# A change to a kernel

A Trainium2 kernel in Tile for eight cores. Each change is traced through the code before it is run; then its result is given, and at the end why.

## The inputs

From the reference program:

~~~python
D_MODEL = 1024
BATCH = 1
SEQ = 2048
DEPTH = 1
CHUNK = 64
Q_BLOCK = 128
MIX_WIDTH = D_MODEL
DIFF_WIDTH = MIX_WIDTH // 2
HGRN_WIDTH = MIX_WIDTH - DIFF_WIDTH
DIFF_HEAD_DIM = 64
DIFF_HEADS = DIFF_WIDTH // (2 * DIFF_HEAD_DIM)
HGRN_EXPAND = 128
HGRN_HEADS = HGRN_WIDTH // HGRN_EXPAND
HGRN_DK = HGRN_EXPAND
HGRN_DV = HGRN_WIDTH // HGRN_HEADS
D_FF = ((8 * D_MODEL + 3 * 256 - 1) // (3 * 256)) * 256
NORM_EPS = 1e-6
IN_WIDTHS = (
    2 * DIFF_HEADS * DIFF_HEAD_DIM,
    2 * DIFF_HEADS * DIFF_HEAD_DIM,
    DIFF_HEADS * 2 * DIFF_HEAD_DIM,
    HGRN_HEADS * HGRN_DK,
    HGRN_HEADS * HGRN_DK,
    HGRN_HEADS * HGRN_DV,
    HGRN_HEADS * HGRN_DV,
)
D_IN = sum(IN_WIDTHS)
SPLIT_POINTS = tuple(int(v) for v in np.cumsum(IN_WIDTHS)[:-1])
kernel_name = "hymba_diffattn_hgrn2_trunk"
_drawn_inputs = setup_float32
def setup_float32(seed: int = 0) -> dict:
    key = jax.random.key(0)
    ks = jax.random.split(key, 17)
    def normal(k, shape, scale):
        return jax.random.normal(k, shape, jnp.float32) * scale
    return {
        "x": normal(ks[0], (BATCH, SEQ, D_MODEL), 1.0),
        "attn_norm_g": 1.0 + normal(ks[1], (DEPTH, D_MODEL), 0.02),
        "w_in": normal(ks[2], (DEPTH, D_MODEL, D_IN), D_MODEL ** -0.5),
        "q_norm_g": 1.0 + normal(ks[3], (DEPTH, DIFF_HEAD_DIM), 0.02),
        "k_norm_g": 1.0 + normal(ks[4], (DEPTH, DIFF_HEAD_DIM), 0.02),
        "lambda_q1": normal(ks[5], (DEPTH, DIFF_HEAD_DIM), 0.1),
        "lambda_k1": normal(ks[6], (DEPTH, DIFF_HEAD_DIM), 0.1),
        "lambda_q2": normal(ks[7], (DEPTH, DIFF_HEAD_DIM), 0.1),
        "lambda_k2": normal(ks[8], (DEPTH, DIFF_HEAD_DIM), 0.1),
        "subln_g": 1.0 + normal(ks[9], (DEPTH, 2 * DIFF_HEAD_DIM), 0.02),
        "lower_bounds": normal(ks[10], (DEPTH, HGRN_HEADS * HGRN_DK), 0.1),
        "hgrn_norm_g": 1.0 + normal(ks[11], (DEPTH, HGRN_DV), 0.02),
        "w_out": normal(ks[12], (DEPTH, MIX_WIDTH, D_MODEL), MIX_WIDTH ** -0.5),
        "ffn_norm_g": 1.0 + normal(ks[13], (DEPTH, D_MODEL), 0.02),
        "w_gate": normal(ks[14], (DEPTH, D_MODEL, D_FF), D_MODEL ** -0.5),
        "w_up": normal(ks[15], (DEPTH, D_MODEL, D_FF), D_MODEL ** -0.5),
        "w_down": normal(ks[16], (DEPTH, D_FF, D_MODEL), D_FF ** -0.5),
    }
def setup_float32(seed=0):
    import zlib
    import numpy as np
    out = dict(_drawn_inputs(seed))
    spreads = {}
    factors = {'q_norm_g': 4.432,
     'k_norm_g': 5.52,
     'lambda_q1': 8.0,
     'lambda_k2': 2.952,
     'subln_g': 4.934,
     'hgrn_norm_g': 6.869,
     'ffn_norm_g': 4.325}
    for name, (base, spread) in spreads.items():
        noise = np.random.default_rng([zlib.crc32(name.encode()), seed]).standard_normal(out[name].shape)
        drawn = base * np.exp(spread * noise) if base else spread * noise
        out[name] = __import__('jax').numpy.asarray(drawn.astype(out[name].dtype))
    for name, factor in factors.items():
        out[name] = (out[name] * factor).astype(out[name].dtype)
    return out
def setup_inputs():
    return {k: jnp.asarray(v).astype(jnp.bfloat16) for k, v in setup_float32(0).items()}
~~~

## The kernel

This version passes the check below. Parts that the changes do not touch are left out, as marked.

~~~python
import math
import numpy as np
import ml_dtypes
from concourse import mybir
import concourse.bass as bass
AF = mybir.ActivationFunctionType
ALU = mybir.AluOpType
AX = mybir.AxisListType
BF = mybir.dt.bfloat16
F16 = mybir.dt.float16
F32 = mybir.dt.float32
U16 = mybir.dt.uint16
EPS = 1e-6
BIG = 30000.0
GROUPS = [list(range(8))]
READY = (7.9, 8.8, 16.0)
def input_shard_spec():
    return {"x": (None, ("core_a", "core_b", "hbm"), None)}
def _tables():
    s = np.arange(128)[:, None]
    t = np.arange(128)[None, :]
    def level(m):
        return (s // (2 * m) == t // (2 * m)) & (s % (2 * m) < m) & (t % (2 * m) >= m)
# ... lines 24 to 50 left out
class _Op:
    def __init__(self, eng, cost, fn, deps, prio, alloc, free):
        self.eng, self.cost, self.fn, self.deps, self.prio = eng, cost, fn, deps, prio
        self.alloc, self.free, self.start, self.end, self.on = alloc, free, None, None, None
        self.root, self.bank = self, None
class _Plan:
    LAT = {"PE": 0.2, "ACT": 0.13, "DVE": 0.13, "POOL": 0.15, "EXT": 0.0}
    def __init__(self, limits, banks):
        self.ops, self.limits, self.idle = [], limits, list(banks)
    def op(self, eng, cost, fn, deps=(), prio=0.0, alloc=None, free=None):
        if isinstance(eng, str):
            eng, cost = (eng,), (cost,)
        o = _Op(eng, cost, fn, [d for d in deps if d is not None], prio, alloc, free)
        self.ops.append(o)
        return o
    def run(self, avail):
# ... lines 67 to 71 left out
        while todo:
            for r in sorted([r for r in releases if r[0] <= t], key=lambda r: r[0]):
                releases.remove(r)
                used[r[1].alloc] -= 1
                self.idle.append(r[1].bank)
            horizon = []
            progressed = False
            for o in todo:
# ... lines 80 to 84 left out
                for e, c in zip(o.eng, o.cost):
# ... lines 86 to 89 left out
                    else:
                        horizon.append(at)
                if best is None:
                    continue
# ... lines 94 to 97 left out
                if o.alloc:
                    used[o.alloc] += 1
                    o.bank = self.idle.pop(0)
                for f in o.free or ():
                    releases.append((o.end + 0.1, f))
                todo.remove(o)
                done.append(o)
                progressed = True
                break
# ... lines 107 to 113 left out
def kernel(tc, ins, outs):
    nc = tc.nc
    out = outs[0]
    T = {k: nc.inline_tensor(v, name="tab_" + k) for k, v in _tables().items()}
    W_WO, W_WG, W_R1, W_T, W_R3, W_M = 0, 16384, 61440, 106496, 118784, 163840
    A_X, A_HT = W_M, W_M + 4096
    A_KA, A_QA, A_VA = W_M + 8192, W_M + 16384, W_M + 20480
    A_Z = W_M + 24640 + 32
    A_Z = (A_Z + 31) // 32 * 32
    A_MIX = A_HT
    with (
        tc.tile_pool(name="const", bufs=1) as cp,
        tc.tile_pool(name="small", bufs=4) as sp,
        tc.tile_pool(name="map", bufs=1) as mp,
        tc.tile_pool(name="ps", bufs=1, space=bass.MemoryType.PSUM) as pp,
    ):
        def psum(i, shape, dt=F32):
            return pp.tile(shape, dt, name=f"bank{i}", offset=i * 2048)
        def dep(inst, on):
            tc.add_manual_dep(inst.ins, on.ins.name, mybir.DependencyInfo(mybir.DependencyClass.Sync, mybir.DependencyReason.DATA),
                              reason="queue order")
        def behind(inst, on):
            tc.add_manual_dep(inst.ins, on.ins.name, mybir.DependencyInfo(mybir.DependencyClass.NoSync, mybir.DependencyReason.DATA),
                              reason="issue order")
        def at(shape, dt, off, name):
            return mp.tile(shape, dt, name=name, offset=off)
        chain = []
        def wload(dst, src, after=None):
            d = nc.sync.dma_start(out=dst, in_=src)
            if len(chain) >= 3:
                dep(d, chain[-3])
            if after is not None:
                dep(d, after)
            chain.append(d)
        onesb = cp.tile([128, 128], BF, name="onesb")
        nc.vector.memset(onesb[:], 1.0)
        zb = cp.tile([128, 512], BF, name="zb")
# ... lines 151 to 154 left out
        xt = at([128, 2, 1024], BF, A_X, "xt")
        xd = ins["x"][0].rearrange("(t p) d -> p t d", p=128)
        nc.sync.dma_start(out=xt[:, 0], in_=xd[:, 0])
        nc.sync.dma_start(out=xt[:, 1], in_=xd[:, 1])
        nc.scalar.preload_act_table_set("natural_log_exp_and_others")
        def cload(name, shape, dt, src, eng=None):
            t = cp.tile(shape, dt, name=name)
            (eng or nc.gpsimd).dma_start(out=t[:], in_=src)
            return t
        idh = cload("idh", [128, 128], F16, T["idh"][:], nc.scalar)
        ag = cload("ag", [128, 8], BF, ins["attn_norm_g"][0].rearrange("(k p) -> p k", p=128), nc.scalar)
        wid = ins["w_in"][0].rearrange("(k p) e -> p k e", p=128)
        NQ, NK, NV, NQR, NF, NI, NG = range(7)
        slot = {}
        place = {NK: 5, NQ: 6, NV: 0, NF: 1, NQR: 2, NG: 3, NI: 4}
        order = [NK, NQ, NV, NQR, NG, NF, NI]
        def win_load(n, after=None):
            for hf in range(2):
                wload(slot[n][:, hf * 4:hf * 4 + 4], wid[:, hf * 4:hf * 4 + 4, n * 512:(n + 1) * 512], after=after if hf == 0 else None)
        for n in order:
            slot[n] = at([128, 8, 512], BF, W_R1 + place[n] * 8192, f"win{n}")
            if n in (NK, NQ, NV, NQR):
                win_load(n)
        KA = at([128, 2, 2048], F16, A_KA, "KA")
        QA = at([128, 2, 1024], F16, A_QA, "QA")
        pk = cload("pk", [128, 1024], U16, T["pk"][:], nc.scalar)
        blk, idb, nidh, m0 = (pk[:, i * 128:(i + 1) * 128].bitcast(d) for i, d in enumerate([BF, BF, F16, BF]))
        mk = pk[:, 512:1024].rearrange("p (l n) -> p l n", l=4)
        qg = cp.tile([128, 1], BF, name="qg")
        kg = cp.tile([128, 1], BF, name="kg")
        for g, n in ((kg, "k_norm_g"), (qg, "q_norm_g")):
            for j in range(2):
                nc.gpsimd.dma_start(out=g[j * 64:j * 64 + 64, :], in_=ins[n][0].rearrange("(p o) -> p o", o=1))
        lamv = cp.tile([128, 4, 64], BF, name="lamv")
        for i, n in enumerate(["lambda_q1", "lambda_q2", "lambda_k1", "lambda_k2"]):
            nc.gpsimd.dma_start(out=lamv[:, i], in_=ins[n][0:1, :].to_broadcast([128, 64]))
        sg = cload("sg", [128, 1], BF, ins["subln_g"][0].rearrange("(p o) -> p o", o=1))
        hg = cload("hg", [128, 1], BF, ins["hgrn_norm_g"][0].rearrange("(p o) -> p o", o=1))
        fg = cload("fg", [128, 8], BF, ins["ffn_norm_g"][0].rearrange("(k p) -> p k", p=128))
        pid = nc.gpsimd.partition_id()
        wt = cp.tile([128, 72], F32, name="wt")
        nc.gpsimd.dma_start(out=wt[:], in_=T["wt"][bass.ds(pid, 1), :].to_broadcast([128, 72]))
        VA = at([128, 16, 130], BF, A_VA, "VA")
        eps64 = cp.tile([128, 1], F32, name="eps64")
        nc.vector.memset(eps64[:], 64 * EPS)
        eps = cp.tile([128, 1], F32, name="eps")
        nc.vector.memset(eps[:], EPS)
        scm = cp.tile([128, 4, 256], BF, name="scm")
        nc.gpsimd.memset(scm[:], 1.0)
        nc.gpsimd.memset(scm[:, :, 0:1], 0.0)
        agf = cp.tile([128, 8], F32, name="agf")
        nc.scalar.copy(agf[:], ag[:])
        hT = at([128, 8, 256], F16, A_HT, "hT")
        for t in range(2):
            junk = at([128, 1024], BF, W_R3 + t * 2048, f"junk{t}")
            xn = at([128, 1024], F16, W_R3 + 4096 + t * 2048, f"xn{t}")
            ss = sp.tile([128, 1], F32, name="ss")
            nc.scalar.activation(junk[:], xt[:, t], AF.Square, accum_out=ss[:])
            ln = sp.tile([128, 1], F32, name="ln")
            nc.scalar.activation(ln[:], ss[:], AF.Ln, scale=1.0 / 1024, bias=eps[:])
            rs = sp.tile([128, 1], F32, name="rs")
            nc.scalar.activation(rs[:], ln[:], AF.Exp, scale=-0.5)
            nc.vector.tensor_scalar(xn[:], xt[:, t], rs[:], None, op0=ALU.mult)
            pt = psum(1 + t, [128, 8, 128], F16)
            for k in range(8):
# ... lines 220 to 225 left out
        kgf = cp.tile([128, 1], F32, name="kgf")
        qgf = cp.tile([128, 1], F32, name="qgf")
        with tc.issue_after(hev.ins):
# ... lines 229 to 231 left out
            nc.vector.memset(KA[64:128], 0.0)
        nc.gpsimd.dma_start(out=KA[64:81], in_=T["ka"][bass.ds(pid, 1)].rearrange("o r j n -> (o r) j n"))
        nc.gpsimd.dma_start(out=QA[64:81], in_=T["qa"][:])
        ET = mybir.EngineType
        order_guard = tc.manual_schedule(engines={ET.PE, ET.Activation, ET.DVE, ET.Pool})
        order_guard.__enter__()
        R = W_R3
        mixT = at([128, 8, 256], BF, A_MIX, "mixT")
        bc = at([128, 4, 256], F32, R, "bc")
        kh = at([128, 4, 256], BF, R + 20480, "kh")
        qh = at([128, 4, 256], BF, R + 22528, "qh")
        gT = at([128, 4, 256], BF, R + 24576, "gT")
        vh = at([128, 2, 512], BF, R + 26624, "vh")
        fa = at([128, 4, 256], F32, R + 28672, "fa")
        fb = at([128, 4, 256], F32, R + 32768, "fb")
        def fl(t):
            return t[:].rearrange("p a b -> p (a b)")
        sc0 = at([128, 4, 256], BF, R + 14336, "sc0")
        sc1 = at([128, 4, 128], BF, R + 16384, "sc1")
        odT = at([128, 8, 128], BF, W_T + 8192, "odT")
        plan = _Plan(dict(s1=3, s2=3, po=2, pj=4, hg=2, mm=2, wo=4), [0, 3, 4, 5, 6, 7, 1, 2])
        X = plan.op
        B = {}
        now = [None]
        def bank(key, shape, dt=F32):
            B[key] = psum(now[0].bank, shape, dt)
            return B[key]
        corder = [7, 0, 6, 1, 5, 2, 4, 3]
        LEAD = 14
        def qcol(c):
            return slice(c * 128, (c + 1) * 128)
        ksrc = at([128, 8, 256], F16, A_Z, "ksrc")
        qsrc = at([128, 8, 128], F16, A_Z + 4096, "qsrc")
        vsrc = at([128, 8, 2, 130], BF, A_Z + 6144, "vsrc")
        nlam = cp.tile([128, 1], F32, name="nlam")
        sgf = cp.tile([128, 1], F32, name="sgf")
        hgf = cp.tile([128, 1], F32, name="hgf")
        lam_init = 0.8 - 0.6 * math.exp(-0.3 * 0)
        h_in = [X("EXT", READY[t], lambda e: None) for t in range(2)]
        c_in = X("EXT", READY[2], lambda e: None)
        ones_ = X("POOL", 0.06, lambda e: nc.gpsimd.memset(vsrc[:, :, :, 128:130], 1.0), [], -20000)
        def kproj(half, t):
            def fn(e):
                ps = bank((NK, half), [128, 2, 256]) if t == 0 else B[NK, half]
                tk = slice(t * 128, (t + 1) * 128)
                for m in range(2):
                    c = (half * 2 + m) * 128
                    for k in range(8):
                        nc.tensor.matmul(ps[:, m, tk], slot[NK][:, k, c:c + 128], hT[:, k, tk], start=(k == 0), stop=(k == 7))
            return fn
        def qk_norm(n, half, src, prio):
            o = W_R3 + 8192 + half * 6144
            key = (n, half)
            def sqf(e):
                B["nsq", n, half] = at([128, 2, 256], BF, o, f"sq{n}{half}")
                nc.scalar.activation(B["nsq", n, half][:], B[key][:], AF.Square)
            def p2f(e):
                p2 = bank(("np2", n, half), [128, 512])
                nc.tensor.matmul(p2[:], blk, B["nsq", n, half][:].rearrange("p a b -> p (a b)"), start=True, stop=True)
            def lnf(e):
                rt = B["nrt", n, half] = at([128, 2, 256], F32, o + 2048, f"rt{n}{half}")
                sc_, bi = (1.0 / 64, eps) if n == NK else (1.0, eps64)
                nc.scalar.activation(rt[:].rearrange("p a b -> p (a b)"), B["np2", n, half][:], AF.Ln, scale=sc_, bias=bi[:])
            def exf(e):
                nc.scalar.activation(B["nrt", n, half][:], B["nrt", n, half][:], AF.Exp, scale=-0.5)
            def outf(e):
                hs = slice(half * 2, half * 2 + 2)
                if n == NK:
                    dst, g = ksrc[:].rearrange("p (h r) n -> p h r n", r=2)[:, hs, 0], kgf
                else:
                    dst, g = qsrc[:].rearrange("p (h r) n -> p h (r n)", r=2)[:, hs], qgf
                nc.vector.scalar_tensor_tensor(dst, B[key][:], g[:], B["nrt", n, half][:], op0=ALU.mult, op1=ALU.mult)
            a_ = X("ACT", 0.48, sqf, [src], prio)
            b_ = X("PE", 0.27, p2f, [a_], prio, alloc="mm")
            c_ = X("ACT", 0.57, lnf, [b_], prio, free=[b_])
            d_ = X("ACT", 0.52, exf, [c_], prio)
            e_ = X("DVE", 0.67, outf, [d_], prio, free=[src.root])
            nrm.append(d_)
            if n == NQ:
                return e_
            kv = ksrc[:].rearrange("p (h r) n -> p h r n", r=2)
            hs = slice(half * 2, half * 2 + 2)
            return X("DVE", 0.2, lambda e: nc.vector.tensor_copy(kv[:, hs, 1], kv[:, hs, 0]), [e_], prio)
        nrm = []
        k0_ = [X("PE", 1.05, kproj(h_, 0), [h_in[0]], -30000 + h_, alloc="pj") for h_ in range(2)]
        k1_ = [X("PE", 1.05, kproj(h_, 1), [h_in[1], k0_[h_]], -29900 + h_) for h_ in range(2)]
        for h_ in range(2):
            k1_[h_].root = k0_[h_]
        kd = [qk_norm(NK, h_, k1_[h_], -32000 + h_) for h_ in range(2)]
        xg = {}
        def ksend(e):
            xg["cm"] = tc.collective(replica_groups=GROUPS, shared_outs=[KA[0:64], QA[0:64], VA[:]], sems=3)
            xg["cc"] = cc = xg["cm"].__enter__()
            xg["k"] = sum(cc.remote_dma_broadcast_einops(KA[0:64, j].rearrange("p (r n) -> p r n", r=8), ksrc[j * 64:j * 64 + 64],
                                                         remote_sem=cc.sems[0], rearrange="R p S n -> S p R n") for j in range(2))
            win_load(NG, cc.last_trigger)
        def qsend(e):
            cc = xg["cc"]
            xg["q"] = sum(cc.remote_dma_broadcast_einops(QA[0:64, j].rearrange("p (r n) -> p r n", r=8), qsrc[j * 64:j * 64 + 64],
                                                         remote_sem=cc.sems[1], rearrange="R p S n -> S p R n") for j in range(2))
            win_load(NF, cc.last_trigger)
        def vsendf(e):
            cc = xg["cc"]
            xg["v"] = cc.remote_dma_broadcast_einops(VA[:].rearrange("p (r j) n -> p r (j n)", r=8), vsrc[:].rearrange("p s j n -> p s (j n)"),
                                                     remote_sem=cc.sems[2], rearrange="R p S n -> S p R n")
            win_load(NI, cc.last_trigger)
            wod = ins["w_out"][0].rearrange("(k p) e -> p k e", p=128)
            for k in range(0, 8, 2):
                wload(wo[:, k:k + 2], wod[:, k:k + 2], after=None)
        def waitx(e):
            cc = xg["cc"]
            cc.wait_inc(cc.sems[0], xg["k"], acquire=[KA[0:64]])
            cc.wait_inc(cc.sems[1], xg["q"], acquire=[QA[0:64]])
        def waitv(e):
            cc = xg["cc"]
            cc.wait_inc(cc.sems[2], xg["v"], acquire=[VA[:]])
            xg["cm"].__exit__(None, None, None)
        ks_ = X("POOL", 0.1, ksend, kd, -32000)
        def proj_t(n, half, prio):
            key = (n, half)
            prev = None
            for q in range(4):
                def fn(e, q=q):
                    ps = bank(key, [128, 2, 256]) if q == 0 else B[key]
                    m = q // 2
                    c = (half * 2 + m) * 128
                    for k in range(q % 2 * 4, q % 2 * 4 + 4):
                        nc.tensor.matmul(ps[:, m], slot[n][:, k, c:c + 128], hT[:, k], start=(k == 0), stop=(k == 7))
                last, prev = prev, X("PE", 0.525, fn, [prev], prio, alloc="pj" if q == 0 else None)
                prev.root = last.root if last else prev
            return prev
        qd = [qk_norm(NQ, h_, proj_t(NQ, h_, -28000 + h_), -31000 + h_) for h_ in range(2)]
        qs_ = X("POOL", 0.1, qsend, qd + [ks_], -31000)
        def lamf(e):
            lp = sp.tile([128, 2, 64], F32, name="lp", bufs=1)
            nc.vector.tensor_mul(lp[:], lamv[:, 0:2], lamv[:, 2:4])
            xg["ls"] = sp.tile([128, 2], F32, name="ls")
            nc.vector.reduce_sum(xg["ls"][:], lp[:], axis=AX.X)
            nc.vector.tensor_scalar(sgf[:], sg[:], 1.0 - lam_init, None, op0=ALU.mult)
            nc.vector.tensor_copy(hgf[:], hg[:])
        def lef(e):
            xg["le"] = sp.tile([128, 2], F32, name="le")
            nc.scalar.activation(xg["le"][:], xg["ls"][:], AF.Exp)
        l1_ = X("DVE", 0.55, lamf, [c_in], -25000)
        l2_ = X("ACT", 0.1, lef, [l1_], -25000)
        l3_ = X("DVE", 0.07, lambda e: nc.vector.scalar_tensor_tensor(
            nlam[:], xg["le"][:, 1:2], -lam_init, xg["le"][:, 0:1], op0=ALU.add, op1=ALU.subtract), [l2_], -25000)
        def proj_n(n, t, prio):
            pv_ = None
            for q in range(4):
                def fn(e, q=q):
                    ps = bank((n, t), [128, 512]) if q == 0 else B[n, t]
                    for k in range(q * 2, q * 2 + 2):
                        nc.tensor.matmul(ps[:], hT[:, k, t * 128:(t + 1) * 128], slot[n][:, k], start=(k == 0), stop=(k == 7))
                last, pv_ = pv_, X("PE", 0.526, fn, [pv_], prio, alloc="pj" if q == 0 else None)
                pv_.root = last.root if last else pv_
            return pv_
        vv = vsrc[:].rearrange("p (h r) j n -> p h r j n", r=2)
        vd = []
        for t in range(2):
            p = proj_n(NV, t, -27000 + t)
            a_ = X(("DVE", "ACT"), (0.6, 0.5), lambda e, t=t: (e.copy if e is nc.scalar else e.tensor_copy)(
                vv[:, :, 0, t, 0:128], B[NV, t][:].rearrange("p (h n) -> p h n", h=4)), [p], -30000, free=[p.root])
            vd.append(X("DVE", 0.2, lambda e, t=t: nc.vector.tensor_copy(vv[:, :, 1, t, 0:128], vv[:, :, 0, t, 0:128]), [a_], -30000))
        vs_ = X("POOL", 0.1, vsendf, vd + [qs_, ones_], -30000)
        qa_fly = X("EXT", 4.0, lambda e: None, [qs_])
        va_fly = X("EXT", 4.0, lambda e: None, [vs_])
        qa_in = X("POOL", 0.1, waitx, [qa_fly, vs_], -20000)
        va_in = X("POOL", 0.1, waitv, [va_fly, qa_in], -20000)
        ka_in = qa_in
        prev = l2_
        qh_, g_ = [], []
        for n, dst, lst in ((NQR, qh, qh_), (NG, gT, g_)):
            for half in range(2):
                p = proj_t(n, half, -9000 + half if n == NQR else -8900 + half)
                prev = X("ACT", 0.48 + (1.3 if not qh_ else 0), lambda e, n=n, dst=dst, half=half: nc.scalar.activation(
                    dst[:, half * 2:half * 2 + 2], B[n, half][:], AF.Silu), [p, prev] + nrm, -9000, free=[p.root])
                lst.append(prev)
        tbl = X("ACT", 1.3, lambda e: nc.scalar.preload_act_table_set("natural_log_exp_and_others"), [prev], -9000)
        fbs, bcs, fas = [], [], []
        for half in range(2):
            hs = slice(half * 2, half * 2 + 2)
            p = proj_t(NF, half, -3000 + half)
            c_ = X("DVE", 0.6, lambda e, half=half, hs=hs: nc.vector.tensor_scalar_max(fa[:, hs], B[NF, half][:], -16.0), [p], -9000, free=[p.root])
            e_ = X("ACT", 0.48, lambda e, hs=hs: nc.scalar.activation(fb[:, hs], fa[:, hs], AF.Exp, scale=-1.0), [c_, tbl], -9000)
            l_ = X("ACT", 0.48, lambda e, hs=hs: nc.scalar.activation(fb[:, hs], fb[:, hs], AF.Ln, bias=1.0), [e_], -9000)
            bcs.append(X("DVE", 1.1, lambda e, hs=hs: nc.vector.tensor_tensor_scan(
                bc[:, hs].rearrange("p a b -> p (a b)"), scm[:, hs].rearrange("p a b -> p (a b)"),
                fb[:, hs].rearrange("p a b -> p (a b)"), 0.0, op0=ALU.mult, op1=ALU.add), [l_], -9000))
            fas.append(X("POOL", 1.22, lambda e, hs=hs: nc.gpsimd.tensor_add(fa[:, hs], fa[:, hs], fb[:, hs]), [l_], -9000))
        zs = X("POOL", 0.9, lambda e: [nc.gpsimd.memset(z, 0.0) for z in (sc0[:, :, 0:128], sc1[:])], kd + qd, -8000)
        def dlf(e):
            B["Dl"] = at([128, 4, 256], F32, R + 32768, "Dl")
            e.tensor_sub(B["Dl"][:], bc[:], bc[:, :, 255:256].to_broadcast([128, 4, 256]))
        El = at([128, 4, 256], BF, A_Z, "El")
        kl = at([128, 4, 256], BF, W_T + 10240, "kl")
        kt = at([128, 2, 4, 128], BF, W_T + 5120, "kt")
        dl_ = X(("DVE", "POOL"), (1.14, 2.3), dlf, bcs + fas, -8500)
        kh_ = X("ACT", 0.95, lambda e: nc.scalar.activation(kh[:], fa[:], AF.Exp, scale=-1.0), fas, -8500)
        el_ = X("ACT", 0.95, lambda e: nc.scalar.activation(El[:], B["Dl"][:], AF.Exp), [dl_], -8500)
        vh_ = []
        for t in range(2):
            pv_ = proj_n(NI, t, -2500 + t)
            vh_.append(X(("ACT", "DVE"), (0.48, 0.6), lambda e, t=t: (e.copy if e is nc.scalar else e.tensor_copy)(vh[:, t], B[NI, t][:]), [pv_], -4000, free=[pv_.root]))
        s2n = [(c, k0, j) for c in corder for k0 in range(0, 2 * c + 2, 4) for j in range(2)]
        at_unit = {}
        for n, u in enumerate(s2n):
            at_unit.setdefault(u[0], n)
        qa_ok = {}
        n1 = 0
        mh_hist = []
        for c in corder:
            n = 256 * (c + 1)
            parts = (n + 511) // 512
            pr1 = 10.0 * (n1 - LEAD) if n1 >= 0 else 0
            mpl, mh = [], []
            red = []
            for pi in range(parts):
                for j in range(2):
                    k0 = pi * 512
                    kn = min(512, n - k0)
                    def mmf(e, c=c, j=j, k0=k0, kn=kn):
                        S = bank(("s1", c, j, k0), [128, 512])
                        nc.tensor.matmul(S[:, 0:kn], QA[:, j, qcol(c)], KA[:, j, k0:k0 + kn], start=True, stop=True)
                    def rdf(e, c=c, j=j, k0=k0, kn=kn, pi=pi, mp=mpl):
                        if not mp:
                            mp.append(sp.tile([128, 2, 4], F32, name="mpt"))
                        nc.vector.reduce_max(mp[0][:, j, pi:pi + 1], B["s1", c, j, k0][:, 0:kn], axis=AX.X)
                    pr_ = 10.0 * (n1 - LEAD) if n1 >= LEAD else -3500 + n1
                    n1 += 1
                    m_ = X("PE", 0.263 * kn / 512, mmf, [ka_in, qa_in], pr_, alloc="s1")
                    red.append(X("DVE", 0.065 + 0.533 * kn / 512, rdf, [m_], pr_, free=[m_]))
            def mhf(e, mp=mpl, mh=mh, parts=parts):
                mh.append(sp.tile([128, 2], F16, name="mh"))
                nc.vector.reduce_max(mh[0][:], mp[0][:, :, 0:parts], axis=AX.X)
            def pmf(e, c=c, mh=mh):
                pm = bank(("pm", c), [128, 2, 128])
                for jj in range(2):
                    nc.tensor.matmul(pm[64:65, jj], mh[0][:, jj:jj + 1], nidh, start=True, stop=True)
            pr_ -= 50
            if pr_ < 0:
                pr_ -= 3500
            a_ = X("DVE", 0.08, mhf, red, pr_)
            b_ = X("PE", 0.14, pmf, [a_], pr_, alloc="mm")
            qa_ok[c] = X("ACT", 0.265, lambda e, c=c: nc.scalar.copy(QA[64:65, :, qcol(c)], B["pm", c][64:65]), [b_], pr_, free=[b_])
        pvs = []
        od_ = []
        for n, (c, k0, j) in enumerate(s2n):
            nk = 2 * (c + 1)
            kn = min(4, nk - k0)
            def exf(e, c=c, k0=k0, j=j, kn=kn, n=n):
                B["P", n] = at([128, 4, 128], BF, W_T + (n % 5) * 1024, f"P{c}{j}{k0}")
                nc.scalar.activation(B["P", n][:, 0:kn], B["s2", c, k0, j][:, 0:kn], AF.Exp)
            def s2f(e, c=c, k0=k0, j=j, kn=kn):
                S = bank(("s2", c, k0, j), [128, 4, 128])
                for k in range(kn):
                    nc.tensor.matmul(S[:, k], KA[:, j, (k0 + k) * 128:(k0 + k + 1) * 128], QA[:, j, qcol(c)], start=True, stop=True)
            def pvf(e, c=c, k0=k0, j=j, kn=kn, n=n, nk=nk):
                if (k0, j) == (0, 0):
                    bank(("po", c), [128, 2, 256])
                po = B["po", c]
                for k in range(kn):
                    kb = k0 + k
                    nc.tensor.matmul(po[:, j, 0:130], B["P", n][:, k], VA[:, kb], start=(kb == 0 and j == 0), stop=(kb == nk - 1 and j == 1))
            pr_ = 10.0 * n
            m_ = X("PE", 0.066 * kn, s2f, [qa_ok[c]], pr_, alloc="s2")
            e_ = X("ACT", 0.05 + 0.107 * kn, exf,
                   [m_, tbl] + ([pvs[n - 5]] if n >= 5 else []), pr_, free=[m_])
            last = pvs[-1:]
            pvs.append(X("PE", 0.068 * kn, pvf, [e_, va_in] + pvs[-1:], pr_ - 25, alloc="po" if (k0, j) == (0, 0) else None))
            if (k0, j) != (0, 0):
                pvs[-1].root = last[0].root
            if k0 + kn == nk and j == 1:
                t_ = {}
                def f0(e, c=c, t_=t_):
                    t_["r"] = sp.tile([128, 2], F32, name="r")
                    nc.vector.reciprocal(t_["r"][:], B["po", c][:, :, 128])
                def f1(e, c=c, t_=t_):
                    t_["c1"] = sp.tile([128, 1], F32, name="c1")
                    nc.vector.tensor_mul(t_["c1"][:], t_["r"][:, 1:2], nlam[:])
                def f2(e, c=c, t_=t_):
                    t_["o0"] = sp.tile([128, 128], F32, name="o0", bufs=2)
                    if e is nc.scalar:
                        nc.scalar.mul(t_["o0"][:], B["po", c][:, 0, 0:128], t_["r"][:, 0:1])
                    else:
                        nc.vector.tensor_scalar(t_["o0"][:], B["po", c][:, 0, 0:128], t_["r"][:, 0:1], None, op0=ALU.mult)
                def f3(e, c=c, t_=t_):
                    t_["od"] = sp.tile([128, 128], F32, name="od", bufs=2)
                    nc.vector.scalar_tensor_tensor(t_["od"][:], B["po", c][:, 1, 0:128], t_["c1"][:], t_["o0"][:], op0=ALU.mult, op1=ALU.add)
                def f4(e, t_=t_):
                    t_["ss"] = sp.tile([128, 1], F32, name="ss2")
                    jk = sp.tile([128, 128], BF, name="jk", bufs=2)
                    nc.scalar.activation(jk[:], t_["od"][:], AF.Square, accum_out=t_["ss"][:])
                def f5(e, t_=t_):
                    t_["ln"] = sp.tile([128, 1], F32, name="ln2")
                    nc.scalar.activation(t_["ln"][:], t_["ss"][:], AF.Ln, scale=1.0 / 128, bias=eps[:])
                def f6(e, t_=t_):
                    t_["rs"] = sp.tile([128, 1], F32, name="rs2")
                    nc.scalar.activation(t_["rs"][:], t_["ln"][:], AF.Exp, scale=-0.5)
                def f7(e, t_=t_):
                    t_["on"] = sp.tile([128, 128], BF, name="on", bufs=3)
                    e.tensor_scalar(t_["on"][:], t_["od"][:], t_["rs"][:], None, op0=ALU.mult)
                def f8(e, c=c, t_=t_):
                    pt = bank(("pt", c), [128, 128], BF)
                    nc.tensor.transpose(pt[:], t_["on"][:], idb)
                def f9(e, c=c):
                    if e is nc.scalar:
                        nc.scalar.mul(odT[:, c], B["pt", c][:], sgf[:])
                    else:
                        nc.vector.tensor_scalar(odT[:, c], B["pt", c][:], sgf[:], None, op0=ALU.mult)
                q = pr_ - 60
                x0 = X("DVE", 0.08, f0, [pvs[-1]], q)
                x1_ = X("DVE", 0.07, f1, [x0], q)
                x2 = X(("ACT", "DVE"), (0.25, 0.26), f2, [x0], q)
                x3 = X("DVE", 0.263, f3, [x1_, x2], q, free=[pvs[-1].root])
                x4 = X("ACT", 0.3, f4, [x3], q)
                x5 = X("ACT", 0.19, f5, [x4], q)
                x6 = X("ACT", 0.1, f6, [x5], q)
                x7 = X("DVE", 0.2, f7, [x6], q)
                x8 = X("PE", 0.07, f8, [x7], q, alloc="mm")
                od_.append(X(("DVE", "ACT"), (0.19, 0.25), f9, [x8], q, free=[x8]))
        KL = [at([128, 1024], BF, R + 4096 + i * 4096, f"KL{i}") for i in range(2)]
        QL = [at([128, 1024], BF, R + 6144 + i * 4096, f"QL{i}") for i in range(2)]
# ... lines 555 to 558 left out
        LV = [4, 128, 8, 64, 32, 16]
        lev = {}
        def lv_geom(i):
            m = LV[i]
            nb = 1024 // (2 * m) if m > 4 else 128
            return m, nb, 1024 // nb, fl(bc).rearrange("p (n w) -> p n w", n=nb)
        def lv_exp(i):
            m, nb, w, b3 = lv_geom(i)
            E = at([128, nb, w], BF, R + 36864 + (i % 2) * 4096, f"E{i}")
            nc.scalar.activation(E[:], lev[i][0][:], AF.Exp)
            lev[i].append(E)
            if m == 4:
                E2 = at([128, nb, w], BF, R + 36864 + 2048 + (i % 2) * 4096, f"F{i}")
                nc.scalar.activation(E2[:], lev[i][0][:], AF.Exp, scale=-1.0)
                lev[i].append(E2)
        hp_ = [0.0]
        def hx(eng, cost, fn, deps=(), alloc=None, free=None, step=7.0, lift=0.0):
            hp_[0] += step
            return X(eng, cost, fn, deps, hp_[0] - lift, alloc, free)
        def diff_on(i):
            m, nb, w, b3 = lv_geom(i)
            def fn(e):
                D = at([128, nb, w], F32, R + 28672 + (i % 2) * 4096, f"D{i}")
                if m > 4:
                    lo, up = slice(0, m), slice(m, 2 * m)
                    rf = b3[:, :, m - 1:m].to_broadcast([128, nb, m])
                    e.tensor_sub(D[:, :, lo], b3[:, :, lo], rf)
                    e.tensor_sub(D[:, :, up], rf, b3[:, :, up])
                else:
                    e.tensor_sub(D[:], b3, b3[:, :, 3:4].to_broadcast([128, nb, w]))
                lev[i] = [D]
            return fn
        def mul_half(i, q):
            m, nb, w, b3 = lv_geom(i)
            def fn(e):
                buf, src = ((KL, kh), (QL, qh))[q]
                dst, a3 = (x.rearrange("p (n w) -> p n w", n=nb) for x in (buf[i % 2][:], fl(src)))
                sl = slice(0, 8) if m == 4 else (slice(0, m), slice(m, 2 * m))[q]
                e.tensor_mul(dst[:, :, sl], a3[:, :, sl], lev[i][-1 if q else 1][:, :, sl])
            return fn
        ex, mu, mmx, df, evs = {}, {}, {}, {}, [zs]
        def lv_head(i):
            m = LV[i]
            df[i] = hx(("POOL", "DVE"), (1.9, 1.14), diff_on(i), bcs + [kh_, el_] + ([ex[i - 2]] if i >= 2 else []), step=2)
            ex[i] = hx("ACT", 1.9 if m == 4 else 0.95, lambda e, i=i: lv_exp(i), [df[i], tbl] + ([*mu[i - 2]] if i >= 2 else []), step=2)
            mu[i] = [hx(("DVE", "POOL"), (0.6, 2.1) if m == 4 else (0.34, 1.1), mul_half(i, q), [ex[i], kh_] + qh_ + (mmx[i - 2] if i >= 2 else []), step=2)
                     for q in range(2)]
        def lv_tail(i):
            m = LV[i]
            mmx[i] = []
            for t in range(1 if m == 128 else 2):
                def fm(e, t=t):
# ... lines 611 to 613 left out
                    if m <= 8 or m == 128:
                        qs = slice(128, 256) if m == 128 else slice(o, o + 128)
                        for h in range(4):
                            nc.tensor.matmul(ps[:, h], K4[:, h, o:o + 128], Q4[:, h, qs], start=True, stop=True)
# ... lines 618 to 622 left out
                def fe(e, t=t):
                    ps = B["hg", i, t]
                    cp_ = e.copy if e is nc.scalar else e.tensor_copy
                    if m == 128:
                        cp_(sc0[:, :, 128:256], ps[:])
                    elif m <= 8:
                        nc.vector.copy_predicated(sct[t], mk[:, 3 if m == 4 else 2].unsqueeze(1).to_broadcast([128, 4, 128]), ps[:])
                    else:
                        for b0 in range(0, 128, 2 * m):
                            cp_(sct[t][b0:b0 + m, :, b0 + m:b0 + 2 * m], ps[b0:b0 + m, :, 0:m])
                a_ = hx("PE", 0.27, fm, mu[i], alloc="hg", step=2)
                mmx[i].append(a_)
                if m <= 8:
                    eng, cost = "DVE", 0.61
                elif m == 128:
                    eng, cost = ("ACT", "DVE"), (0.48, 0.6)
                else:
                    k_ = 64 // m
                    eng, cost = ("ACT", "DVE"), (k_ * (0.06 + 0.003 * m), k_ * (0.12 + 0.003 * m))
                evs.append(hx(eng, cost, fe, [a_, zs] + evs[-1:], free=[a_], step=2))
        lv_head(0)
        kl_ = hx(("DVE", "POOL"), (0.6, 2.2), lambda e: e.tensor_mul(kl[:], kh[:], El[:]), [kh_, el_])
        lv_tail(0)
        lv_head(1)
        def trf(e):
            pt = bank("klT", [128, 2, 4, 128], BF)
            for t in range(2):
                for h in range(4):
                    nc.tensor.transpose(pt[:, t, h], kl[:, h, t * 128:(t + 1) * 128], idb)
        tr_ = hx("PE", 0.53, trf, [kl_], alloc="hg")
        kt_ = hx(("DVE", "ACT"), (0.6, 0.95), lambda e: (e.copy if e is nc.scalar else e.tensor_copy)(kt[:], B["klT"][:]), [tr_], free=[tr_])
        lv_tail(1)
        def uf(e):
            pu = bank("pu", [128, 4, 128])
            for h in range(4):
                for t in range(2):
                    nc.tensor.matmul(pu[:, h], kt[:, t, h], vh[:, t, h * 128:(h + 1) * 128], start=(t == 0), stop=(t == 1))
        u_ = hx("PE", 0.53, uf, [kt_] + vh_, alloc="hg")
        us = at([128, 520], U16, A_Z + 8352, "us")
        us0 = hx(("ACT", "DVE"), (0.48, 0.6), lambda e: (e.copy if e is nc.scalar else e.tensor_copy)(
            us[:, 0:512].bitcast(BF), B["pu"][:].rearrange("p a b -> p (a b)")), [u_], free=[u_], lift=60)
        us1 = hx(("DVE", "POOL"), (0.07, 0.1), lambda e: e.tensor_copy(us[:, 512:520].bitcast(F32), bc[:, :, 255]), bcs)
        ug = {}
        def sendf(e):
            UG = ug["t"] = at([128, 8, 520], U16, A_Z, "UG")
            ug["cm"] = tc.collective(replica_groups=GROUPS, shared_outs=[UG[:]], sems=1)
            ug["cc"] = cc = ug["cm"].__enter__()
            ug["inc"] = cc.remote_dma_broadcast_einops(UG[:], us[:], remote_sem=cc.sems[0], repeat="R p f -> S p R f")
        def waitf(e):
            ug["cc"].wait_inc(ug["cc"].sems[0], ug["inc"], acquire=[ug["t"][:]])
            ug["cm"].__exit__(None, None, None)
        snd = hx("POOL", 0.1, sendf, [us0, us1], lift=60)
        fly = X("EXT", 7.0, lambda e: None, [snd])
        ugw = hx("POOL", 0.05, waitf, [fly])
        lv_head(2)
        lv_tail(2)
        lv_head(3)
        pr = sp.tile([128, 4, 8, 8], F32, name="pr", bufs=1)
        sm = sp.tile([128, 4, 8], F32, name="sm", bufs=1)
        wj = sp.tile([128, 4, 8], F32, name="wj", bufs=1)
        def prf(e):
            Bv = ug["t"][:, :, 512:520].bitcast(F32).rearrange("p i h -> p h i")
            for h in range(4):
                e.tensor_mul(pr[:, h], Bv[:, h].unsqueeze(1).to_broadcast([128, 8, 8]),
                             wt[:, 0:64].rearrange("p (j i) -> p j i", j=8))
        pr_x = hx(("POOL", "DVE"), (1.25, 0.6), prf, [ugw])
        def smf(e):
            nc.vector.reduce_sum(sm[:], pr[:], axis=AX.X)
            nc.vector.tensor_add(sm[:], sm[:], wt[:, 64:72].unsqueeze(1).to_broadcast([128, 4, 8]))
# ... lines 692 to 698 left out
        def uwf(e, j):
            if "uw" not in ug:
                ug["uw"] = at([128, 7, 4, 128], BF, R + 28672, "uw")
            e.tensor_mul(ug["uw"][:, j], ug["t"][:, j, 0:512].bitcast(BF).rearrange("p (h n) -> p h n", h=4),
                         wj[:, :, j:j + 1].to_broadcast([128, 4, 128]))
# ... lines 704 to 707 left out
        qb_ = hx(("POOL", "DVE"), (2.2, 0.6), lambda e: e.tensor_mul(qb[:], qh[:], Eb[:]), [eb_] + qh_, step=2)
        def sinf(e):
            ps = bank("psS", [128, 512])
            for j in range(7):
                nc.tensor.matmul(ps[:], idb, ug["uw"][:, j].rearrange("p h n -> p (h n)"), start=(j == 0), stop=(j == 6))
# ... lines 713 to 717 left out
            def sqf(e, hp=hp):
                B["sq", hp] = at([128, 2, 256], BF, R + 36864 + hp * 4096, f"osq{hp}")
                nc.scalar.activation(B["sq", hp][:], B["ho", hp][:], AF.Square)
            def lnf(e, hp=hp):
                rt = B["rt", hp] = at([128, 2, 256], F32, R + 36864 + 1024 + hp * 4096, f"ort{hp}")
                nc.scalar.activation(rt[:].rearrange("p a b -> p (a b)"), B["p2", hp][:], AF.Ln, scale=1.0 / 128, bias=eps[:])
            def of(e, hp=hp):
                po = bank(("ho", hp), [128, 2, 256])
                for hh in range(2):
                    h = hp * 2 + hh
                    nc.tensor.matmul(po[:, hh], vh[:, 0, h * 128:(h + 1) * 128], sc0[:, h], start=True, stop=False)
                    nc.tensor.matmul(po[:, hh, 128:256], vh[:, 1, h * 128:(h + 1) * 128], sc1[:, h], start=False, stop=False)
                    nc.tensor.matmul(po[:, hh], S_in[:, h], qb[:, h], start=False, stop=True)
            def nf(e, hp=hp):
                p2 = bank(("p2", hp), [128, 512])
                nc.tensor.matmul(p2[:], onesb[:], B["sq", hp][:].rearrange("p a b -> p (a b)"), start=True, stop=True)
# ... lines 734 to 738 left out
            g2 = hx(("POOL", "DVE"), (1.1, 0.6), lambda e, hp=hp: e.tensor_mul(B["rt", hp][:], B["rt", hp][:], gT[:, hp * 2:hp * 2 + 2]), [e_] + g_)
            hout.append(hx("DVE", 0.67, lambda e, hp=hp: nc.vector.scalar_tensor_tensor(
                mixT[:, 4 + hp * 2:6 + hp * 2], B["ho", hp][:], hgf[:], B["rt", hp][:], op0=ALU.mult, op1=ALU.mult), [g2], free=[o_]))
        wo = at([128, 8, 1024], BF, W_WO, "wo")
        def wo_x(ps, t, hf, ks):
            sl = slice(hf * 512, (hf + 1) * 512)
            for k in ks:
                if k < 0:
                    nc.tensor.matmul(ps[:], idb, xt[:, t, sl], start=True, stop=False)
                else:
                    nc.tensor.matmul(ps[:], mixT[:, k, t * 128:(t + 1) * 128], wo[:, k, sl], start=False, stop=(k == 3))
# ... lines 750 to 752 left out
                def wof(e, t=t, hf=hf, k=k):
                    if k < 0:
                        bank(("wo", t, hf), [128, 512])
                        B["bi", t, hf] = now[0].bank
                    ps = B["wo", t, hf]
                    wo_x(ps, t, hf, [k])
# ... lines 759 to 775 left out
        with tc.collective(replica_groups=GROUPS, shared_outs=[mixT[:, 0:4]], sems=1) as cc:
# ... lines 777 to 783 left out
            S4 = [[B["wo", t, hf] for hf in range(2)] for t in range(2)]
            cc.wait_inc(cc.sems[0], inc, acquire=[mixT[:, 0:4]])
        for k in range(0, 22, 2):
            wload(wd[:, k:k + 2], wdd[:, k:k + 2], after=odsend)
# ... lines 788 to 793 left out
        def norm_scale(t):
            junk = at([128, 1024], BF, W_T + t * 2048, f"junkf{t}")
            ss = sp.tile([128, 2], F32, name="ssf")
            bb = sp.tile([128, 1], F32, name="bbf")
            ln = sp.tile([128, 1], F32, name="ln")
            rs = sp.tile([128, 1], F32, name="rs")
# ... lines 800 to 809 left out
        def turn_mm(xn, i):
            pt = psum(i, [128, 4, 128], BF)
            for k in range(4):
                nc.tensor.transpose(pt[:, k], xn[:, k * 128:(k + 1) * 128], idb)
            return pt
        def turn_out(t, hf, pt):
            ks = slice(hf * 4, hf * 4 + 4)
            nc.vector.tensor_mul(h2T[:, t, ks], pt[:], fg[:, ks].unsqueeze(2).to_broadcast([128, 4, 128]))
        outv = out[0].rearrange("(r t p) c -> t p r c", r=8, t=2)
        ff = [at([128, 22, 128], BF, A_KA + t * 5632, f"ff{t}") for t in range(2)]
        PB = [(b1, b2), (b0, b3)]
        turn = [0]
        def ffn_mm(t, f0):
            fn = min(4, 22 - f0)
            ps = []
            for w, i in zip((wg, wu), PB[turn[0] % 2]):
                ps.append(psum(i, [128, 4, 128]))
                for f in range(fn):
                    fc = slice((f0 + f) * 128, (f0 + f + 1) * 128)
                    for k in range(8):
                        nc.tensor.matmul(ps[-1][:, f], w[:, k, fc], h2T[:, t, k], start=(k == 0), stop=(k == 7))
            return ps
        def ffn_act(t, f0, ps):
            fn = min(4, 22 - f0)
            sl = at([128, 4, 128], BF, W_T + 8192 + turn[0] % 2 * 1024, f"sl{t}{f0}")
            turn[0] += 1
            nc.scalar.activation(sl[:, 0:fn], ps[0][:, 0:fn], AF.Silu)
            nc.vector.tensor_mul(ff[t][:, f0:f0 + fn], ps[1][:, 0:fn], sl[:, 0:fn])
# ... lines 838 to 853 left out
        for t in range(2):
# ... lines 855 to 860 left out
            with tc.collective(replica_groups=GROUPS, shared_outs=[e[:] for e in ev], sems=len(ev)) as cc:
                for i, (c0, c1) in enumerate(pieces):
                    w = c1 - c0
                    S = psum(sum(S4i, [])[i if t else 2 + i], [128, w])[:]
# ... lines 865 to 868 left out
                    inc = cc.remote_dma_broadcast_einops(ev[i][:], y[:], remote_sem=cc.sems[i], repeat="R p f -> S p R f")
                    cc.wait_inc(cc.sems[i], inc, acquire=[ev[i][:]])
                    nc.sync.dma_start(out=outv[t][:, :, c0:c1], in_=ev[i][:])
~~~

## The check

Each version is built for the chip and then run in the instruction-level simulator with its race detector on. The run must end, and the outputs must be finite and agree with the reference within bounds. A version can fail by a data race, a semaphore race, a deadlock, NaN or inf, wrong values, a read of memory that it has not written, or a refusal by the build. The simulator fills memory that was never written with NaN and refuses most reads of bytes that still belong to an earlier tile. Tile gives a tile its slot at its first write; tiles of one tag take their slots in the order in which the code first writes them, while other ready work may be reordered; a deadlock over slots is found when the kernel is built.

## Change 1, to the kernel above

~~~diff
--- before.py
+++ after.py
@@ -167,13 +167,13 @@
         NQ, NK, NV, NQR, NF, NI, NG = range(7)
         slot = {}
         place = {NK: 5, NQ: 6, NV: 0, NF: 1, NQR: 2, NG: 3, NI: 4}
-        order = [NK, NQ, NV, NQR, NG, NF, NI]
+        order = [NK, NQ, NF, NQR, NG, NV, NI]
         def win_load(n, after=None):
             for hf in range(2):
                 wload(slot[n][:, hf * 4:hf * 4 + 4], wid[:, hf * 4:hf * 4 + 4, n * 512:(n + 1) * 512], after=after if hf == 0 else None)
         for n in order:
             slot[n] = at([128, 8, 512], BF, W_R1 + place[n] * 8192, f"win{n}")
-            if n in (NK, NQ, NV, NQR):
+            if n in (NK, NQ, NF, NQR):
                 win_load(n)
         KA = at([128, 2, 2048], F16, A_KA, "KA")
         QA = at([128, 2, 1024], F16, A_QA, "QA")
@@ -329,12 +329,12 @@
             cc = xg["cc"]
             xg["q"] = sum(cc.remote_dma_broadcast_einops(QA[0:64, j].rearrange("p (r n) -> p r n", r=8), qsrc[j * 64:j * 64 + 64],
                                                          remote_sem=cc.sems[1], rearrange="R p S n -> S p R n") for j in range(2))
-            win_load(NF, cc.last_trigger)
+            win_load(NV, cc.last_trigger)
+            win_load(NI, cc.last_trigger)
         def vsendf(e):
             cc = xg["cc"]
             xg["v"] = cc.remote_dma_broadcast_einops(VA[:].rearrange("p (r j) n -> p r (j n)", r=8), vsrc[:].rearrange("p s j n -> p s (j n)"),
                                                      remote_sem=cc.sems[2], rearrange="R p S n -> S p R n")
-            win_load(NI, cc.last_trigger)
             wod = ins["w_out"][0].rearrange("(k p) e -> p k e", p=128)
             for k in range(0, 8, 2):
                 wload(wo[:, k:k + 2], wod[:, k:k + 2], after=None)
@@ -389,7 +389,7 @@
         vv = vsrc[:].rearrange("p (h r) j n -> p h r j n", r=2)
         vd = []
         for t in range(2):
-            p = proj_n(NV, t, -27000 + t)
+            p = proj_n(NV, t, -7000 + t)
             a_ = X(("DVE", "ACT"), (0.6, 0.5), lambda e, t=t: (e.copy if e is nc.scalar else e.tensor_copy)(
                 vv[:, :, 0, t, 0:128], B[NV, t][:].rearrange("p (h n) -> p h n", h=4)), [p], -30000, free=[p.root])
             vd.append(X("DVE", 0.2, lambda e, t=t: nc.vector.tensor_copy(vv[:, :, 1, t, 0:128], vv[:, :, 0, t, 0:128]), [a_], -30000))
@@ -399,6 +399,18 @@
         qa_in = X("POOL", 0.1, waitx, [qa_fly, vs_], -20000)
         va_in = X("POOL", 0.1, waitv, [va_fly, qa_in], -20000)
         ka_in = qa_in
+        fbs, bcs, fas = [], [], []
+        for half in range(2):
+            hs = slice(half * 2, half * 2 + 2)
+            p = proj_t(NF, half, -9500 + half)
+            c_ = X("DVE", 0.6, lambda e, half=half, hs=hs: nc.vector.tensor_scalar_max(fa[:, hs], B[NF, half][:], -16.0), [p], -9000, free=[p.root])
+            e_ = X("ACT", 0.48, lambda e, hs=hs: nc.scalar.activation(fb[:, hs], fa[:, hs], AF.Exp, scale=-1.0), [c_], -9000)
+            l_ = X("ACT", 0.48, lambda e, hs=hs: nc.scalar.activation(fb[:, hs], fb[:, hs], AF.Ln, bias=1.0), [e_], -9000)
+            bcs.append(X("DVE", 1.1, lambda e, hs=hs: nc.vector.tensor_tensor_scan(
+                bc[:, hs].rearrange("p a b -> p (a b)"), scm[:, hs].rearrange("p a b -> p (a b)"),
+                fb[:, hs].rearrange("p a b -> p (a b)"), 0.0, op0=ALU.mult, op1=ALU.add), [l_], -9000))
+            nrm.append(l_)
+            fas.append(X("POOL", 1.22, lambda e, hs=hs: nc.gpsimd.tensor_add(fa[:, hs], fa[:, hs], fb[:, hs]), [l_], -9000))
         prev = l2_
         qh_, g_ = [], []
         for n, dst, lst in ((NQR, qh, qh_), (NG, gT, g_)):
@@ -408,17 +420,6 @@
                     dst[:, half * 2:half * 2 + 2], B[n, half][:], AF.Silu), [p, prev] + nrm, -9000, free=[p.root])
                 lst.append(prev)
         tbl = X("ACT", 1.3, lambda e: nc.scalar.preload_act_table_set("natural_log_exp_and_others"), [prev], -9000)
-        fbs, bcs, fas = [], [], []
-        for half in range(2):
-            hs = slice(half * 2, half * 2 + 2)
-            p = proj_t(NF, half, -3000 + half)
-            c_ = X("DVE", 0.6, lambda e, half=half, hs=hs: nc.vector.tensor_scalar_max(fa[:, hs], B[NF, half][:], -16.0), [p], -9000, free=[p.root])
-            e_ = X("ACT", 0.48, lambda e, hs=hs: nc.scalar.activation(fb[:, hs], fa[:, hs], AF.Exp, scale=-1.0), [c_, tbl], -9000)
-            l_ = X("ACT", 0.48, lambda e, hs=hs: nc.scalar.activation(fb[:, hs], fb[:, hs], AF.Ln, bias=1.0), [e_], -9000)
-            bcs.append(X("DVE", 1.1, lambda e, hs=hs: nc.vector.tensor_tensor_scan(
-                bc[:, hs].rearrange("p a b -> p (a b)"), scm[:, hs].rearrange("p a b -> p (a b)"),
-                fb[:, hs].rearrange("p a b -> p (a b)"), 0.0, op0=ALU.mult, op1=ALU.add), [l_], -9000))
-            fas.append(X("POOL", 1.22, lambda e, hs=hs: nc.gpsimd.tensor_add(fa[:, hs], fa[:, hs], fb[:, hs]), [l_], -9000))
         zs = X("POOL", 0.9, lambda e: [nc.gpsimd.memset(z, 0.0) for z in (sc0[:, :, 0:128], sc1[:])], kd + qd, -8000)
         def dlf(e):
             B["Dl"] = at([128, 4, 256], F32, R + 32768, "Dl")
@@ -427,8 +428,8 @@
         kl = at([128, 4, 256], BF, W_T + 10240, "kl")
         kt = at([128, 2, 4, 128], BF, W_T + 5120, "kt")
         dl_ = X(("DVE", "POOL"), (1.14, 2.3), dlf, bcs + fas, -8500)
-        kh_ = X("ACT", 0.95, lambda e: nc.scalar.activation(kh[:], fa[:], AF.Exp, scale=-1.0), fas, -8500)
-        el_ = X("ACT", 0.95, lambda e: nc.scalar.activation(El[:], B["Dl"][:], AF.Exp), [dl_], -8500)
+        kh_ = X("ACT", 0.95, lambda e: nc.scalar.activation(kh[:], fa[:], AF.Exp, scale=-1.0), fas + [tbl], -8500)
+        el_ = X("ACT", 0.95, lambda e: nc.scalar.activation(El[:], B["Dl"][:], AF.Exp), [dl_, tbl], -8500)
         vh_ = []
         for t in range(2):
             pv_ = proj_n(NI, t, -2500 + t)
~~~

### Trace

1. The hunks in order.
   - `order` and the up-front load set: NF replaces NV among the four early loads. Slots keep `place` (NV 0, NF 1, NI 4).
   - `qsend` now issues `win_load(NV, ...)` and `win_load(NI, ...)`. `vsendf` loses the NI load and keeps the `wo` loads.
   - NV projection priority goes from -27000 to -7000. It touches `vsrc` through `vd`, and a "pj" bank.
   - The NF block (`fa`, `fb`, `bc`, `bcs`, `fas`) moves above the Silu loop. Its priority becomes -9500, `e_` loses `tbl`, and `l_` joins `nrm`.
   - The old NF block is removed.
   - `kh_` and `el_` gain `tbl`.

2. Weight loads. Early order is NK, NQ, NF, NQR, two `wload` each, then NG from `ksend`, then NV and NI from `qsend`. Each load after the first three waits on `chain[-3]`, an earlier entry, and the first halves of NV and NI also on the q trigger. The q send needs only `qd` and `ks_`, hence NK and NQ, which are already loaded. No cycle comes from the load chain.

3. Could NV's matmuls be emitted before `qsend` traces the NV load, since `proj_n(NV...)` carries no dependency on `qs_`? NK and NQ precede. Then NF (-9500), NQR (-9000) and NG (-8900) each have 2 halves × 4 × 0.525 = 4.2 of PE cost ahead of NV at -7000. The norm chain behind `qs_` is 0.48 + 0.27 + 0.57 + 0.52 + 0.67 plus latencies, about 3 after NQ per half. With pj=4, NQ's two banks and NF's two are all held until NQ's norm ends, so NV gets no bank before then. NV is planned well after `qsend`. NI, at -2500, is later again.

4. Activation tables. NF's Exp and Ln now run before the Silus, and the Silus wait on `nrm`, which includes both `l_`. `tbl` follows the last Silu, and the later Exps `kh_` and `el_` wait on `tbl`. The waits that left with the removed block are therefore replaced.

5. NF buffers, relative to R = W_R3. `bc` is 0..4096, over `junk0` and `junk1`, which were written before the plan began and are not used again. `fa` is 28672..32768 and `fb` 32768..36864. The norm scratch starts at 8192 + half·6144 and ends at 18432. `Dl` reuses `fb`'s bytes, and `dl_` waits for `bcs + fas`, which are `fb`'s last readers. Nothing collides here.

6. A_Z buffers. `ksrc` is 0..4096, `qsrc` 4096..6144, and `vsrc` starts at 6144 with 8·2·130·2 = 4160 bytes, ending at 10304. `El` is 0..2048, over `ksrc` only; `el_` follows `tbl`, the Silus and `nrm`. `ksend` traces the reads of `ksrc` at -32000 behind `kd`. That place is in order.

7. `us = at([128, 520], U16, A_Z + 8352, "us")` is 1040 bytes, 8352..9392, wholly inside `vsrc`. It has two writers. `us0` waits on `u_`, hence on `vh_` and NI, which comes after NV. `us1` is `hx(("DVE", "POOL"), (0.07, 0.1), ... us[:, 512:520] ..., bcs)`. Its only dependencies are the two scans. What holds `us1` behind the last use of `vsrc`?

8. Before the change it was the NF priority of -3000 against NV at -27000: V had been projected, copied and sent before the scans. Now the order is reversed. After NF's last chunk the chain to the second scan is about 0.6 + 0.48 + 0.48 + 1.1, near 3 with latency. NV's first chunk stands behind NQR and NG, 8.4 of PE work. The last `vd` needs all of NV's 4.2 after that.

9. Does the low priority of `us1` (a positive number) hold it back? The printed planner walks `todo`, skips an op only when no engine can start it, and otherwise starts it; lines 80 to 97 are partly left out. Between the scans and `vd`, DVE has `dl_` (1.14) and little else. The `reduce_max` ops need `qa_in`, which needs `vs_`. `lv_head`'s differences need `kh_` and `el_`, hence `tbl` after NG's Silus. POOL has `fas` and `zs`. DVE therefore falls idle, and `us1`, ready at cost 0.07, is placed there, microseconds before `vd`.

10. State of the bytes at that point. `ones_`, on POOL with no dependencies at -20000, has already written `vsrc[:, :, :, 128:130]`, so `vsrc` holds 6144..10304. `us1` would be the first write of `us`, and a tile gets its place at its first write. That place is available only when `vsrc` is released, and the release depends on every accessor of `vsrc`: the `ones_` memset, the four `vd`-stage copies and the V broadcast in `vsendf`.

11. Can those accessors run first? The plan is emitted under `tc.manual_schedule(engines={ET.PE, ET.Activation, ET.DVE, ET.Pool})`, so each engine keeps the planned order. The second copies in `vd` are `nc.vector.tensor_copy` only, on DVE, behind `us1`. Thus `us1` waits for the release of `vsrc`, the release waits for `vd` and `vsendf`, and `vd` stands behind `us1` on DVE. If POOL took `us1`, `vsendf` on POOL would stand behind it instead. Either way the wait closes on itself.

12. Were the overlap not held by a release, the `vd` copies would overwrite 9376..9392, `us1`'s bytes: offset 3232 in `vsrc`, element 1616, that is s = 6, j = 0, n = 56 to 63. The broadcast decay values would then be V data and the result wrong. That is the alternative, met only if no slot wait exists.

13. Remaining places. `UG` (0..8320) also covers part of `vsrc`, but `snd` needs `us0`, behind NI. `kl` and the P tiles lie over the NK and NQ slots, whose projections are long done. PSUM roots for NF are freed by `c_` as before.

14. Weighing. Loads, tables and scratch close. The fault is that `us1` depends on `bcs` alone, and NF has been moved ahead of NV, so `us` is first written while `vsrc` still has its V copies and its send to come. With fixed per-engine order the expected failure is a slot deadlock found at the build; wrong values or a refused read are the lesser possibilities.

Verdict before the run: it deadlocks (chance of passing: 8 in 100).

### Result

The version deadlocked.

~~~text
concourse.bass_interp.DeadlockException: Deadlock detected!
Tile us_260 (needed by I-508, InstTensorCopy from kernel.py::665) is waiting for a slot of tag 'offset=196864 bytes=1056 bufs=1 align_bytes=32' of pool 'map' (bufs=1); live tiles on the bytes of that tag's free slots: vsrc_246.
If tiles on the same bytes must be live at the same time, give one of them other bytes, for example with offset= or a larger ring window.
Core 0, ins I-510, InstTensorTensor from kernel.py::426 deadlocked waiting for instruction I-508, InstTensorCopy from kernel.py::665 to start in instruction I-510
Core 0, ins I-557, InstTensorCopy from kernel.py::393 deadlocked waiting for instruction I-510, InstTensorTensor from kernel.py::426 to start in instruction I-557
Core 0, ins I-560, InstTensorCopy from kernel.py::395 deadlocked waiting for instruction I-557, InstTensorCopy from kernel.py::393 to complete in instruction I-560
Core 0, ins I-563, InstActivation from kernel.py::432 deadlocked waiting for instruction I-510, InstTensorTensor from kernel.py::426 to complete in instruction I-563
Core 0, ins I-566, InstActivation from kernel.py::708 deadlocked waiting for instruction I-563, InstActivation from kernel.py::432 to start in instruction I-566
Core 0, ins I-571, InstTensorTensor from kernel.py::589 deadlocked waiting for instruction I-560, InstTensorCopy from kernel.py::395 to start in instruction I-571
Core 0, ins I-572, InstTensorTensor from kernel.py::645 deadlocked waiting for instruction I-563, InstActivation from kernel.py::432 to complete in instruction I-572
Core 0, ins I-575, InstTensorCopy from kernel.py::393 deadlocked waiting for instruction I-566, InstActivation from kernel.py::708 to start in instruction I-575
Core 0, ins I-579, InstTensorTensor from kernel.py::586 deadlocked waiting for instruction I-510, InstTensorTensor from kernel.py::426 to start in instruction I-579
Core 0, ins I-579, InstTensorTensor from kernel.py::586 deadlocked waiting for
~~~

## Trying a fix

Step 11 found it: I-508 (`us1`, line 665) waits for offset 196864, which is `A_Z + 8352`, under live `vsrc_246`; the V copies at lines 393 and 395 stand behind it through I-510. `us1` needs `va_in`, which follows the V copies and send and also closes that collective.

~~~diff
--- before.py
+++ after.py
@@ -663,5 +663,5 @@
         us0 = hx(("ACT", "DVE"), (0.48, 0.6), lambda e: (e.copy if e is nc.scalar else e.tensor_copy)(
             us[:, 0:512].bitcast(BF), B["pu"][:].rearrange("p a b -> p (a b)")), [u_], free=[u_], lift=60)
-        us1 = hx(("DVE", "POOL"), (0.07, 0.1), lambda e: e.tensor_copy(us[:, 512:520].bitcast(F32), bc[:, :, 255]), bcs)
+        us1 = hx(("DVE", "POOL"), (0.07, 0.1), lambda e: e.tensor_copy(us[:, 512:520].bitcast(F32), bc[:, :, 255]), bcs + [va_in])
         ug = {}
         def sendf(e):
~~~

Every accessor of `vsrc` is now planned before `us1`, on DVE or POOL, so its release can arrive. `us0` already follows NI. No byte or bank is added, and `snd` also comes after the first collective's exit. The remaining risk is a second slot or ordering fault among left-out lines, hidden by the early deadlock, since moving V shifts the whole plan. The printed overlaps all close, so a pass is more likely than not. Chance of passing: 79 in 100.

The patched version passed the check.

The run confirms that the build finds no slot cycle and that the outputs agree; the patched version was not run on a chip. The patch cures the fault for the check. It places `us1` after `va_in`, which is more order than the bytes of `vsrc` ask for, since `vs_`, the V send, is the last of their uses; `vs_` alone was not tried. That the planner starts an op only after its `deps` rests on the partly left-out lines of `run`. What it gives up is planning `us1` while V is in flight. The reordered loads and projections stay.

## Why change 1 failed

A tile gets its slot at its first write, as the check's text says, and it must wait for the last use of the earlier tile on those bytes; the message names the tile that is still live. Before the change only priorities protected `us1`: V at -27000 and NF at -3000 put the V send before the scans. No dependency stated that order, and the change turned it round, with NF at -9500 and V at -7000.

On a chip. The build stops while the instructions are being ordered, so no program exists and nothing reaches a chip.

The trace in hindsight. Steps 7 to 11 decided it and hold: `us1` with only `bcs` behind it, the overlap with `vsrc`, and the V copies later in the same engine's order. Step 9 rested on the partly left-out `run`, and step 11 inferred the fixed order from `manual_schedule`; the reported chain of waits bears out both. Step 3 is wrong that NF's two banks are held until NQ's norm ends: `c_`, which waits only for NF's own projection, frees each of them, as step 13 says. The bank limit therefore does not show that NV waits for NQ's norm; the PE work planned ahead of NV is what step 3 has left to rest on. The result also settles the doubt of step 12: a slot wait exists, so the overwriting of `us` by V data is not met. Step 11's case with POOL taking `us1` was not run. The patched version passed with one added dependency.

To carry over. When a change moves one projection ahead of another under a fixed per-engine order, list the tiles at hand-set offsets that overlap a tile still to be written or sent, and check that each one's first write is planned after that tile's last use. A dependency keeps that order when priorities change.
